# A change to a kernel

A Trainium2 kernel in Tile for eight cores. Each change is traced through the code before it is run; then its result is given, and at the end why.

## The inputs

From the reference program:

~~~python
D_MODEL = 1024
BATCH = 1
SEQ = 2048
DEPTH = 1
N_META = 16
RWKV_HEADS = 8
RWKV_HEAD_DIM = 64
RWKV_DIM = RWKV_HEADS * RWKV_HEAD_DIM
DECAY_LORA = 64
AAA_LORA = 64
GATE_LORA = 128
RWKV_GN_EPS = RWKV_HEAD_DIM * 1e-5
ATTN_Q_HEADS = 8
ATTN_KV_HEADS = 2
ATTN_HEAD_DIM = 64
ATTN_GROUP = ATTN_Q_HEADS // ATTN_KV_HEADS
ATTN_DIM = ATTN_Q_HEADS * ATTN_HEAD_DIM
KV_DIM = ATTN_KV_HEADS * ATTN_HEAD_DIM
WINDOW = 128
BLOCK = 128
REL_BUCKETS = 32
REL_MAX_EXACT = 16
REL_MAX_DIST = 128
D_FF = 2816
CONV_WIDTH = 3
NORM_EPS = 1e-6
MASK_VALUE = -1e30
RWKV_IN = 3 * RWKV_DIM + DECAY_LORA + AAA_LORA + GATE_LORA
ATTN_IN = ATTN_DIM + 2 * KV_DIM
IN_DIM = RWKV_IN + ATTN_IN
MIX_DIM = RWKV_DIM + ATTN_DIM
kernel_name = "hymba_rwkv7_swa_convffn_layer"
_first_inputs = setup_float32
_narrow_inputs = setup_float32
~~~

The reference program's inputs, by name, type and shape, before any split over the cores:

~~~text
x: bfloat16 [1, 2048, 1024]
meta_tokens: bfloat16 [16, 1024]
rel_bias: bfloat16 [32, 8]
norm1_w: bfloat16 [1, 1024]
w_in: bfloat16 [1, 1024, 2560]
shift_mu: bfloat16 [1, 1792]
decay_w0: bfloat16 [1, 512]
decay_up: bfloat16 [1, 64, 512]
aaa_a0: bfloat16 [1, 512]
aaa_up: bfloat16 [1, 64, 512]
gate_up: bfloat16 [1, 128, 512]
k_k: bfloat16 [1, 512]
k_a: bfloat16 [1, 512]
r_k: bfloat16 [1, 8, 64]
lnx_w: bfloat16 [1, 512]
lnx_b: bfloat16 [1, 512]
q_norm_w: bfloat16 [1, 64]
k_norm_w: bfloat16 [1, 64]
sinks: bfloat16 [1, 8]
w_out: bfloat16 [1, 1024, 1024]
norm2_w: bfloat16 [1, 1024]
w_up: bfloat16 [1, 1024, 5632]
conv_w: bfloat16 [1, 3, 5632]
conv_b: bfloat16 [1, 5632]
w_down: bfloat16 [1, 2816, 1024]
~~~

## The kernel

This version passes the check below. Parts that the changes do not touch are left out, as marked.

~~~python
import math
import numpy as np
import concourse.bass as bass
from concourse import mybir
from concourse.expressions import smax, smin
from concourse.libnrt import ArmIdentity
from concourse.replica_groups import get_dma_mask_from_physical
from concourse.kernels.custom_comms.mesh import tile_mesh_allgather_device
F32 = mybir.dt.float32
BF = mybir.dt.bfloat16
ACT = mybir.ActivationFunctionType
ALU = mybir.AluOpType
AX = mybir.AxisListType
GROUP = [list(range(8))]
T = 258
C = 43
NCH = 6
CA = 86
HALO = 128
MCOL = HALO + T
NU = 402
NEG = -1e30
WB = 304
WM = 624
def input_shard_spec():
    return {}
def _bf(a):
    import ml_dtypes
    return np.ascontiguousarray(np.asarray(a, np.float32).astype(ml_dtypes.bfloat16))
def _bucket(d):
    d = np.maximum(d, 0)
    df = np.maximum(d, 16).astype(np.float32)
    large = 16 + (np.log(df / np.float32(16)) / np.float32(math.log(8.0)) * np.float32(16)).astype(np.int32)
    large = np.minimum(large, 31)
    return np.where(d < 16, d, large)
def _consts():
    i128 = np.arange(128)
    cols = {}
    parts = []
    off = 0
    def add(name, arr):
        nonlocal off
        full = np.zeros((128, arr.shape[1]), np.float32)
        full[: arr.shape[0]] = arr
        cols[name] = (off, arr.shape[0], arr.shape[1])
        off += arr.shape[1]
        parts.append(full)
    add("ident", np.eye(128))
    blk = (i128[:, None] // 64 == i128[None] // 64).astype(np.float32)
# ... lines 50 to 54 left out
    t = np.arange(C)[None]
    def st2(m):
        full = np.zeros((128, m.shape[1]))
        full[0:C] = m
        full[64:64 + C] = m
        return full
# ... lines 61 to 84 left out
def kernel(tc, ins, outs):
    nc = tc.nc
    out = outs[0]
    V, S, G, PE = nc.vector, nc.scalar, nc.gpsimd, nc.tensor
    cols, carr, _ = _consts()
    NCC = carr.shape[1]
    const_d = nc.inline_tensor(_bf(carr), name="kconst")
# ... lines 92 to 94 left out
    flag_d = nc.inline_tensor(pc, name="kflag")
# ... lines 96 to 102 left out
    rst_d = nc.inline_tensor(_bf(rs_m.reshape(128, 4 * T)), name="krst")
    scr_b = nc.dram_tensor("scr_b", [8, WB + WM], BF)
    out_mine = nc.dram_tensor("out_mine", [T, 1024], BF)
    out_all = nc.dram_tensor("out_all", [8 * T, 1024], BF)
    pid = nc.partition_id()
# ... lines 108 to 110 left out
    with es:
        sb = es.enter_context(tc.sbuf_pool(name="sb", bufs=1))
        wp = es.enter_context(tc.sbuf_pool(name="wp", bufs=1))
# ... lines 114 to 116 left out
        ch1 = ch1s.enter_context(tc.sbuf_pool(name="ch1", bufs=1, reuse_waits="tile"))
        tmp = sb = nrms.enter_context(tc.sbuf_pool(name="nrm", bufs=1, reuse_waits="tile"))
        def P(dt=F32):
            return psp.tile([128, 512 if dt == F32 else 1024], dt, name="ps", tag="ps", bufs=5)
        def PA(dt=F32):
            return psp.tile([128, 512 if dt == F32 else 1024], dt, name="pa", tag="pa", bufs=3)
        def per(shape, dt, name):
            return sb.tile(shape, dt, name=name, tag=name, bufs=1)
        def pc1(shape, dt, name):
            return ch1.tile(shape, dt, name=name, tag=name, bufs=1)
        def keep(shape, dt, name):
            return sbp.tile(shape, dt, name=name, tag=name, bufs=1)
# ... lines 129 to 131 left out
        EPS = {1024e-6: 0, 64e-6: 1, 64 * 64e-5: 2}
        def rsq(o, i, eps, op):
            if op == ALU.max:
                S.activation(o, i, ACT.Abs_reciprocal_sqrt)
            else:
                S.activation(o, i, ACT.Abs_reciprocal_sqrt, bias=epsc[0:o.shape[0], EPS[eps]:EPS[eps] + 1])
        cst = keep([128, NCC], BF, "cst")
        nc.scalar.dma_start(cst[:], const_d[:, :])
        def K(name):
            o, p, w = cols[name]
            return cst[0:p, o:o + w]
        ident = K("ident")
        flag = keep([128, 2], F32, "flag")
        nc.gpsimd.dma_start(flag[:], flag_d[bass.ds(pid, 1), :, :].rearrange("a p c -> (a p) c"))
        rst = keep([128, 4 * T], BF, "rst")
        xr = [tmp.tile([128, 1024], BF, name=f"xr{i}", tag=f"xr{i}", bufs=1) for i in range(4)]
        h0 = smax(pid * T - 144, 0)
        m0 = smax(pid * T - 16, 0)
        mt16 = tmp.tile([16, 1024], BF, name="mt16", bufs=1)
        nc.sync.dma_start(xr[1][0:16, :], x[bass.ds(m0, 16), :])
        nc.sync.dma_start(xr[1][16:128, :], x[bass.ds(pid * T, 112), :])
        nc.sync.dma_start(mt16[:], ins["meta_tokens"][:, :])
        nc.sync.dma_start(xr[2][:], x[bass.ds(pid * T + 112, 128), :])
        nc.sync.dma_start(xr[3][0:2, :], x[bass.ds(pid * T + 240, 2), :])
        nc.sync.dma_start(xr[3][2:18, :], ins["meta_tokens"][:, :])
        nc.sync.dma_start(xr[0][:], x[bass.ds(h0, 128), :])
        wi = ins["w_in"][0].rearrange("(k p) n -> p k n", p=128)
        wic = [None] * 5
        for i in (3, 1, 0, 2, 4):
            wic[i] = wp.tile([128, 8, 512], BF, name=f"wi{i}", tag="w", bufs=6)
            nc.sync.dma_start(wic[i][:], wi[:, :, 512 * i:512 * i + 512])
        def w_in(k, a, b):
            i = a // 512
            return wic[i][:, k, a - 512 * i:b - 512 * i]
        vrow = tmp.tile([60, 128], BF, name="vrow", bufs=1)
        VR = {}
        r0 = 0
        for nm, n in (("shift_mu", 14), ("decay_w0", 4), ("aaa_a0", 4), ("k_k", 4), ("k_a", 4), ("r_k", 4),
                      ("lnx_w", 4), ("lnx_b", 4), ("norm1_w", 8), ("norm2_w", 8)):
            VR[nm] = r0
            src = ins[nm][0]
            if nm == "r_k":
                src = src.flatten()
            nc.scalar.dma_start(vrow[r0:r0 + n, :], src.rearrange("(n p) -> n p", p=128))
            r0 += n
        for nm in ("q_norm_w", "k_norm_w"):
            VR[nm] = r0
            for hh in range(2):
                nc.scalar.dma_start(vrow[r0:r0 + 1, 64 * hh:64 * hh + 64], ins[nm][0:1, :])
            r0 += 1
        crow = [tmp.tile([88, 128], BF, name=f"crow{i}", bufs=1) for i in range(2)]
        for i in range(2):
            nc.scalar.dma_start(crow[0][44 * i:44 * i + 44, :], ins["conv_w"][0, i].rearrange("(n p) -> n p", p=128))
        nc.scalar.dma_start(crow[1][0:44, :], ins["conv_w"][0, 2].rearrange("(n p) -> n p", p=128))
        nc.scalar.dma_start(crow[1][44:88, :], ins["conv_b"][0].rearrange("(n p) -> n p", p=128))
        lora = keep([128, 512], BF, "lora")
        nc.scalar.dma_start(lora[0:64, :], ins["decay_up"][0])
        nc.scalar.dma_start(lora[64:128, :], ins["aaa_up"][0])
        gup = keep([128, 512], BF, "gup")
        nc.scalar.dma_start(gup[:], ins["gate_up"][0])
        nc.scalar.dma_start(rst[:], rst_d[:, :])
        relb0 = per([33, 8], BF, "relb0")
        V.memset(relb0[32:33, :], 1.0)
        nc.scalar.dma_start(relb0[0:32, :], ins["rel_bias"][:, :])
        snk0 = per([128, 8], BF, "snk0")
        nc.scalar.dma_start(snk0[:], ins["sinks"][0:1, :].partition_broadcast(128))
        relb = per([33, 8], BF, "relb")
        snk = keep([128, 8], BF, "snk")
        for o_, i_ in ((relb, relb0), (snk, snk0)):
# ... lines 201 to 203 left out
        for i in range(2):
            woc.append(wp.tile([128, 8, 512], BF, name=f"wo{i}", tag="w", bufs=6))
# ... lines 206 to 208 left out
        for i in range(11):
            wt = wp.tile([128, 8, 2, 256], BF, name=f"wu{i}", tag="w", bufs=6)
# ... lines 211 to 213 left out
        vec = keep([128, 60], F32, "vec")
        ps = P(dt=BF)
        PE.transpose(ps[:, 0:60], vrow[:], ident[0:60, 0:60])
        V.tensor_copy(vec[:], ps[:, 0:60])
        cvec = keep([128, 176], F32, "cvec")
        for i in range(2):
            ps = P(dt=BF)
            PE.transpose(ps[:, 0:88], crow[i][:], ident[0:88, 0:88])
            V.tensor_copy(cvec[:, 88 * i:88 * i + 88], ps[:, 0:88])
        def vc(nm, i=0):
            o = VR[nm] + i
            return vec[:, o:o + 1]
        def vr(nm, n):
            return vec[:, VR[nm]:VR[nm] + n]
        omu = keep([128, 14], F32, "omu")
        V.tensor_scalar(omu[:], vr("shift_mu", 14), -1.0, 1.0, ALU.mult, ALU.add)
        w0h = keep([128, 8], F32, "w0h")
        V.tensor_scalar(w0h[:], vec[:, VR["decay_w0"]:VR["decay_w0"] + 8], 0.5, None, ALU.mult)
        kas = keep([128, 8], F32, "kas")
        V.tensor_scalar(kas[:, 0:4], vr("k_a", 4), 0.5, None, ALU.mult)
        V.tensor_scalar(kas[:, 4:8], vr("k_a", 4), -0.5, 1.0, ALU.mult, ALU.add)
        n32 = keep([128, 16], F32, "n32")
        V.tensor_scalar(n32[:], vec[:, VR["norm1_w"]:VR["norm1_w"] + 16], 32.0, None, ALU.mult)
        lw8 = keep([128, 4], F32, "lw8")
        V.tensor_scalar(lw8[:], vr("lnx_w", 4), 8.0, None, ALU.mult)
        kn8 = keep([128, 1], F32, "kn8")
        V.tensor_scalar(kn8[:], vc("k_norm_w"), 8.0, None, ALU.mult)
        snkn = keep([128, 8], F32, "snkn")
        V.tensor_scalar(snkn[:], snk[:], -1.0, None, ALU.mult)
        bv = tmp.tile([8, WB + WM], BF, name="bv", bufs=1)
        o_oh = cols["onehot"][0]
        for a, b in ((0, 512), (512, WB + WM)):
            ps = P()
            PE.matmul(ps[0:8, 0:b - a], relb[:], cst[0:33, o_oh + a:o_oh + b], start=True, stop=True)
            V.tensor_copy(bv[:, a:b], ps[0:8, 0:b - a])
        nc.gpsimd.dma_start(scr_b[:, :], bv[:])
        mtz = tmp.tile([16, 1024], BF, name="mtz", bufs=1)
# ... lines 251 to 253 left out
        uT = pc1([128, 8, NU], BF, "uT")
# ... lines 255 to 258 left out
        for i in (1, 2, 3, 0):
            n = rows[i]
            ssq = tmp.tile([128, 1], F32, name="ssq", tag="ssq", bufs=4)
            scr = tmp.tile([128, 1024], BF, name="scrx", tag="scrx", bufs=2)
            S.activation(scr[0:n, :], xr[i][0:n, :], ACT.Square, accum_out=ssq[0:n, :])
            rs = tmp.tile([128, 1], F32, name="rs", tag="rs", bufs=4)
            rsq(rs[0:n, :], ssq[0:n, :], 1024e-6, ALU.add)
            xn = tmp.tile([128, 1024], BF, name=f"xn{i}", tag=f"xn{i}", bufs=1)
            V.tensor_scalar(xn[0:n, :], xr[i][0:n, :], rs[0:n, :], None, ALU.mult)
            xs.append((i, xn))
        for i, xn in xs:
            n = rows[i]
            for kh in range(2):
# ... lines 272 to 275 left out
                V.tensor_tensor(uT[:, 4 * kh:4 * kh + 4, coff[i]:coff[i] + n], pv[:, :, 0:n],
                                n32[:, 4 * kh:4 * kh + 4].unsqueeze(2).to_broadcast([128, 4, n]), ALU.mult)
        for i in (1, 2, 3):
            n = 2 if i == 3 else 128
# ... lines 280 to 286 left out
        tmp = sb = e2s.enter_context(tc.sbuf_pool(name="e2", bufs=2, reuse_waits="tile"))
        pm = per([128, 14, T], BF, "pm")
        for m in (12, 13, 4, 5, 6, 7, 0, 1, 2, 3, 8, 9, 10, 11):
            ps = P()
# ... lines 291 to 293 left out
            tm = tmp.tile([128, T], F32, name="tm", tag="tm", bufs=3)
            S.activation(tm[:], ps[:, 1:T + 1], ACT.Copy, scale=omu[:, m:m + 1])
            V.scalar_tensor_tensor(pm[:, m, :], ps[:, 0:T], vc("shift_mu", m), tm[:], ALU.mult, ALU.add)
        rT, kT, vT = pm[:, 0:4, :], pm[:, 4:8, :], pm[:, 8:12, :]
        th_w = tmp.tile([128, T], BF, name="th_w", bufs=1)
        S.activation(th_w[0:64, :], pm[0:64, 12, :], ACT.Tanh)
        V.tensor_copy(th_w[64:128, :], pm[64:128, 12, :])
        sg = tmp.tile([128, T], BF, name="sg", bufs=1)
# ... lines 302 to 305 left out
        for i in range(4):
# ... lines 307 to 310 left out
            PE.matmul(ps[:, 0:T], lora[64:128, 128 * i:128 * i + 128], th_w[64:128, :], start=True, stop=True)
            S.activation(ta[:, i, :], ps[:, 0:T], ACT.Tanh, bias=w0h[:, 4 + i:5 + i], scale=0.5)
        gT = pc1([128, 4, T], BF, "gT")
        for i in range(4):
            ps = P()
            PE.matmul(ps[:, 0:T], gup[:, 128 * i:128 * i + 128], sg[:], start=True, stop=True)
            S.copy(gT[:, i, :], ps[:, 0:T])
        qn = pc1([128, 4, T], BF, "qn")
        for i in range(4):
# ... lines 320 to 323 left out
            q2 = tmp.tile([128, NU], BF, name="q2", tag="q2", bufs=1)
            S.activation(q2[:, 0:T], ps[:, 0:T], ACT.Square)
            qs = tmp.tile([128, NU], F32, name="qs", tag="qs", bufs=1)
# ... lines 327 to 329 left out
            rq = tmp.tile([128, NU], F32, name="rq", tag="rq", bufs=1)
            rsq(rq[:, 0:T], ps2[:, 0:T], 64e-6, ALU.add)
            V.tensor_tensor(qn[:, i, :], qs[:, 0:T], rq[:, 0:T], ALU.mult)
        kn = pc1([128, 2, NU], BF, "kn")
        wkd = per([128, 8, 2, 128], BF, "wkd")
        for dd in range(2):
            G.tensor_copy(wkd[:, :, :, 64 * dd:64 * dd + 64], wic[4][:, :, 256:384].rearrange("p k (g d) -> p k g d", g=2))
        for g in range(2):
# ... lines 338 to 340 left out
            q2 = tmp.tile([128, NU], BF, name="q2", tag="q2", bufs=1)
            S.activation(q2[:], ps[:, 0:NU], ACT.Square)
            qs = tmp.tile([128, NU], F32, name="qs", tag="qs", bufs=1)
# ... lines 344 to 346 left out
            rq = tmp.tile([128, NU], F32, name="rq", tag="rq", bufs=1)
            rsq(rq[:], ps2[:, 0:NU], 64e-6, ALU.add)
            V.tensor_tensor(kn[:, g, :], qs[:], rq[:], ALU.mult)
        vtok = []
        for j in range(3):
            if j < 2:
                uv = tmp.tile([128, 8, 102], BF, name="uv", tag="uv", bufs=1)
# ... lines 354 to 357 left out
            for (src, o, n) in ((uT, 86 * j, 128), (uv, 0, 102)):
# ... lines 359 to 361 left out
                vt = ch1.tile([128, 128], BF, name=f"vtok{j}{n}", tag=f"vtok{j}{n}", bufs=1)
                S.copy(vt[0:n, :], ps[0:n, 0:128])
                vtok.append(vt)
        f4 = lambda t_: t_.rearrange("p a b -> p (a b)")
        q4 = lambda t_: t_.rearrange("p a (c s) -> p a c s", c=NCH)
        CD = math.exp(-0.5) * 0.5
        lwt = tw
        V.tensor_scalar(f4(lwt), f4(tw), -CD, -CD, ALU.mult, ALU.add)
        cs = per([128, 4 * T], F32, "cs")
        V.tensor_tensor_scan(cs[:], rst[:], f4(lwt), 0.0, ALU.mult, ALU.add)
        cs4 = cs[:].rearrange("p (a c s) -> p a c s", a=4, c=NCH)
        ep = per([128, 4, NCH, C + 1], BF, "ep")
        V.memset(ep[:, :, :, 0:1], 1.0)
        Dend = pc1([128, 4, NCH], F32, "Dend")
        S.activation(Dend[:], cs4[:, :, :, C - 1], ACT.Exp)
        Dcu = pc1([128, 4 * NCH], F32, "Dcu")
        G.tensor_copy(Dcu[:].rearrange("p (c a) -> p c a", a=4), Dend[:].rearrange("p a c -> p c a"))
        em = per([128, 4, NCH, C], BF, "em")
        S.activation(em[:].rearrange("p a c s -> p (a c s)"), cs[:], ACT.Exp, scale=-1.0)
        S.activation(ep[:].rearrange("p a c s -> p (a c) s")[:, :, 1:C + 1], cs[:].rearrange("p (x s) -> p x s", s=C), ACT.Exp)
        kkr = per([128, 4, T], BF, "kkr")
        for i in range(4):
            V.tensor_scalar(kkr[:, i, :], kT[:, i, :], vc("k_k", i), None, ALU.mult)
        sq = tmp.tile([128, 4, T], BF, name="sq", tag="sq4", bufs=2)
        V.tensor_tensor(f4(sq[:]), f4(kkr[:]), f4(kkr[:]), ALU.mult)
        rn = per([128, 4, T], F32, "rn")
        for i in range(4):
            ps = P()
            PE.matmul(ps[:, 0:T], K("blk"), sq[:, i, :], start=True, stop=True)
            rsq(rn[:, i, :], ps[:, 0:T], 1e-24, ALU.max)
        kk = kkr
        V.scalar_tensor_tensor(f4(kk[:]), f4(rn[:]), 1e12, f4(kkr[:]), ALU.min, ALU.mult)
        SP = 21
        ARf = pc1([128, 4 * NCH * 2 * C + SP], BF, "AR")
        btf = pc1([128, 4 * T + SP], BF, "bt")
        ktf = pc1([128, 4 * T + SP], BF, "kt")
        bhf = pc1([128, 4 * T + SP], BF, "bh")
        khf = pc1([128, 4 * T + SP], BF, "kh_")
        for t_ in (ARf, btf, ktf, bhf, khf):
            G.memset(t_[:, t_.shape[1] - SP:], 0.0)
        AR = ARf[:, 0:8 * T].rearrange("p (a c x s) -> p a c x s", a=4, c=NCH, x=2)
        bt, kt, bh, kh_ = (t_[:, 0:4 * T].rearrange("p (a c s) -> p a c s", a=4, c=NCH) for t_ in (btf, ktf, bhf, khf))
        V.scalar_tensor_tensor(AR[:, :, :, 0, :].rearrange("p a c s -> p (a c) s"),
                               f4(kk[:]).rearrange("p (x s) -> p x s", s=C), -1.0,
                               ep[:, :, :, 0:C].rearrange("p a c s -> p (a c) s"), ALU.mult, ALU.mult)
        V.tensor_tensor(AR[:, :, :, 1, :], q4(rT), ep[:, :, :, 1:C + 1], ALU.mult)
        sga = tmp.tile([128, 4, T], BF, name="sga", tag="sq4", bufs=2)
        V.tensor_scalar(f4(sga[:]), f4(ta[:]), 0.5, 0.5, ALU.mult, ALU.add)
        V.tensor_tensor(f4(sga[:]), f4(sga[:]), f4(kk[:]), ALU.mult)
        V.tensor_tensor(btf[:, 0:4 * T], f4(sga[:]), em[:].rearrange("p a c s -> p (a c s)"), ALU.mult)
        k2 = per([128, 4, T], BF, "k2")
        for i in range(4):
            V.tensor_scalar(k2[:, i, :], ta[:, i, :], kas[:, i:i + 1], kas[:, 4 + i:5 + i], ALU.mult, ALU.add)
        V.tensor_tensor(f4(k2[:]), f4(k2[:]), f4(kT), ALU.mult)
        V.tensor_tensor(ktf[:, 0:4 * T], f4(k2[:]), em[:].rearrange("p a c s -> p (a c s)"), ALU.mult)
        Db = Dend[:].unsqueeze(3).to_broadcast([128, 4, NCH, C])
        V.tensor_tensor(bh, bt, Db, ALU.mult)
        V.tensor_tensor(kh_, kt, Db, ALU.mult)
        brk = tmp.tile([128, 4, T], BF, name="brk", tag="sq4", bufs=2)
        for i in range(4):
            V.scalar_tensor_tensor(brk[:, i, :], rT[:, i, :], vc("r_k", i), k2[:, i, :], ALU.mult, ALU.mult)
        bvl = pc1([128, 4, T], BF, "bvl")
        for i in range(4):
            ps = P()
            PE.matmul(ps[:, 0:T], K("blk"), brk[:, i, :], start=True, stop=True)
            V.tensor_tensor(bvl[:, i, :], ps[:, 0:T], vT[:, i, :], ALU.mult)
            V.tensor_scalar(bvl[:, i, :], bvl[:, i, :], vc("lnx_b", i), None, ALU.add)
        NU4 = 4 * NCH
        hs2 = [slice(0, 64), slice(64, 128)]
        hc2 = [slice(0, C), slice(64, 64 + C)]
        RHS = pc1([128, NU4, 128], BF, "RHS")
        tokl = {}
        for nm in ("bh", "kh", "v"):
            tokl[nm] = pc1([128, NU4, 64], BF, "tok_" + nm)
        pmf = f4(pm[:])
        for g in range(3):
            for q_i, nm in enumerate(("a", "v", "bh", "kh")):
                ps = P(dt=BF)
                pv = ps[:, 0:512].rearrange("p (u d) -> p u d", u=8)
                for i in range(8):
                    c, a = 2 * g + i // 4, i % 4
                    u = a * NCH + c
                    src, o = {"a": (ARf, 2 * u * C), "bh": (bhf, u * C), "kh": (khf, u * C), "v": (pmf, (8 + a) * T + C * c)}[nm]
                    for hs in hs2:
                        PE.transpose(pv[hs, i, :], src[hs, o:o + 64], ident[hs, hs])
                dst = RHS[:, 8 * g:8 * g + 8, 0:64] if nm == "a" else tokl[nm][:, 8 * g:8 * g + 8, :]
                if q_i % 2 == 0:
                    S.copy(dst, pv)
                else:
                    V.tensor_copy(dst, pv)
        AM = pc1([128, NU4, 5 * C], BF, "AM")
        e2s.close()
        tmp = sb = ch2s.enter_context(tc.sbuf_pool(name="ch2", bufs=2, reuse_waits="tile"))
# ... lines 455 to 457 left out
        for v in range(12):
            ps = PA()
            pv = ps[:, 0:10 * C].rearrange("p (w s) -> p w s", w=2)
            for w in range(2):
                un = 2 * v + w
                c, a = un // 4, un % 4
                u = a * NCH + c
                for hs in hs2:
                    ar = ARf[hs, 2 * u * C:2 * u * C + 2 * C]
                    PE.matmul(pv[hs, w, 0:2 * C], btf[hs, u * C:u * C + 64], ar, start=True, stop=True)
                    PE.matmul(pv[hs, w, 2 * C:4 * C], ktf[hs, u * C:u * C + 64], ar, start=True, stop=True)
                    PE.matmul(pv[hs, w, 4 * C:5 * C], ARf[hs, 2 * u * C:2 * u * C + 64], btf[hs, u * C:u * C + C], start=True, stop=True)
            V.tensor_tensor(AM[:, 2 * v:2 * v + 2, :], pv, K("maskA").unsqueeze(1).to_broadcast([128, 2, 5 * C]), ALU.mult)
        for g in range(3):
            ps = PA()
            pv = ps[:, :].rearrange("p (u d) -> p u d", u=8)
            for i in range(8):
                u = 8 * g + i
                for hs, hc in zip(hs2, hc2):
                    PE.matmul(pv[hs, i, :], AM[hc, u, 2 * C:2 * C + 64], tokl["v"][hc, u, :], start=True, stop=True)
# ... lines 478 to 481 left out
        XTf = [tmp.tile([128, 8 * C + SP], BF, name=f"XT{g}", tag=f"XT{g}", bufs=1) for g in range(3)]
        Yf = [tmp.tile([128, 8 * C + SP], BF, name=f"Y{g}", tag=f"Y{g}", bufs=1) for g in range(3)]
        X = [AM[:, 8 * g:8 * g + 8, 4 * C:5 * C] for g in range(3)]
        XT, Y1 = ([t_[:, 0:8 * C].rearrange("p (u s) -> p u s", u=8) for t_ in L] for L in (XTf, Yf))
# ... lines 486 to 492 left out
        for lv in range(1, 6):
            def mm8(L, R):
                ps = PA()
                pv = ps[:, 0:8 * C].rearrange("p (u s) -> p u s", u=8)
                for i in range(8):
                    for hs, hc in zip(hs2, hc2):
                        PE.matmul(pv[hs, i, :], L(hc, i), R[hc, i, :], start=True, stop=True)
                return pv
            for g in range(3):
                pv = mm8(lambda hc, i: AM[hc, 8 * g + i, 0:64], X[g])
                V.tensor_tensor(Y1[g], pv, bc8(mlev[:, lv, :]), ALU.mult)
                pv = mm8(lambda hc, i: Yf[g][hc, i * C:i * C + 64], XT[g])
                if lv < 5:
                    pv2 = mm8(lambda hc, i: XTf[g][hc, i * C:i * C + 64], Y1[g])
# ... lines 507 to 513 left out
        WZ = per([128, NU4, 128], BF, "WZ")
        for v in range(6):
            ps = PA()
            pv = ps[:, :].rearrange("p (u s) -> p u s", u=4)
            for i in range(4):
                u = 4 * v + i
                for hs, hc in zip(hs2, hc2):
                    PE.matmul(pv[hs, i, :], XTf[u // 8][hc, (u % 8) * C:(u % 8) * C + 64], RHS[hc, u, :], start=True, stop=True)
# ... lines 522 to 525 left out
        MU = per([128, NCH, 4, 128], BF, "MU")
        MT = per([128, NCH, 4, 64], BF, "MT")
        QT = per([128, NU4, C], BF, "QT")
        YL = per([128, NU4, C], BF, "YL")
        def bank4(w):
            ps = PA()
            return ps[:, 0:4 * w].rearrange("p (a d) -> p a d", a=4)
        def mm4(pv, L, R, **kw):
            for a in range(4):
                for hs in hs2:
                    PE.matmul(pv[hs, a, :], L[hs, a, :], R[hs, a, :], **(kw or dict(start=True, stop=True)))
# ... lines 537 to 553 left out
        PP = per([128, 3, 4, 128], BF, "PP")
        PT = per([128, 3, 4, 64], BF, "PT")
# ... lines 556 to 565 left out
        pv = bank4(128)
# ... lines 567 to 569 left out
        pv = bank4(128)
# ... lines 571 to 591 left out
        tmp = sb = ats.enter_context(tc.sbuf_pool(name="at", bufs=1, reuse_waits="tile"))
# ... lines 593 to 603 left out
        for j in range(3):
            qc = slice(CA * j, CA * j + CA)
            mx = tmp.tile([CA, 8], F32, name="mx", tag="mx", bufs=2)
# ... lines 607 to 622 left out
            nm_ = tmp.tile([CA, 8], F32, name="nm_", tag="nm_", bufs=2)
            V.scalar_tensor_tensor(nm_[:], mx[:], -1.0, snkn[0:CA, :], ALU.mult, ALU.min)
            den = tmp.tile([CA, 8], F32, name="den", tag="den", bufs=2)
            es_ = tmp.tile([CA, 8], F32, name="es_", tag="es_", bufs=2)
            V.tensor_tensor(mx[:], nm_[:], snk[0:CA, :], ALU.add)
            S.activation(es_[:], mx[:], ACT.Exp)
            Pb = tmp.tile([CA, 8, 230], BF, name="Pb", tag="Pb", bufs=2)
# ... lines 630 to 632 left out
            rden = tmp.tile([CA, 8], F32, name="rden", tag="rden", bufs=2)
            V.reciprocal(rden[:].rearrange("p (g x q) -> p g q x", g=2, q=2), den[:].rearrange("p (g q x) -> p g q x", g=2, q=2))
            pT = []
            for part, (o, n) in enumerate(((0, 128), (128, 102))):
# ... lines 637 to 640 left out
                pt = tmp.tile([128, 8, CA], BF, name=f"pT{part}", tag=f"pT{part}", bufs=2)
# ... lines 642 to 650 left out
            ob = tmp.tile([CA, 8, 64], BF, name="ob", tag="ob", bufs=2)
# ... lines 652 to 658 left out
        tmp = sb = ch2
# ... lines 660 to 694 left out
        for a in range(4):
            ps = P()
            PE.matmul(ps[:, 0:T], K("center"), yT[:, a, :], start=True, stop=True)
            y2 = tmp.tile([128, T], BF, name="y2", tag="y2", bufs=2)
            S.activation(y2[:], ps[:, 0:T], ACT.Square)
            yc = tmp.tile([128, T], F32, name="yc", tag="yc", bufs=2)
# ... lines 701 to 703 left out
            rv = tmp.tile([128, T], F32, name="rv", tag="rv", bufs=2)
# ... lines 705 to 712 left out
        tmp = sb = late
        w_dn = late.tile([128, 22, 1024], BF, name="w_dn")
# ... lines 715 to 718 left out
        s2 = tmp.tile([128, 8, T], BF, name="s2", bufs=1)
# ... lines 720 to 725 left out
        ps = P()
        for f in range(8):
            PE.matmul(ps[:, 0:T], K("ones"), s2[:, f, :], start=(f == 0), stop=(f == 7))
        rs2 = tmp.tile([128, T], F32, name="rs2", bufs=1)
# ... lines 730 to 737 left out
        V.memset(tails[:, 0, :], 0.0)
        def cw(t_, m):
            return cvec[:, 44 * t_ + m:44 * t_ + m + 1]
        for i in range(22):
            hc = []
            for m in (i, 22 + i):
# ... lines 744 to 746 left out
                hs_ = tmp.tile([128, T], BF, name="hs_", tag="hs_", bufs=4)
# ... lines 748 to 750 left out
                ac = tmp.tile([128, T - 2], BF, name="ac", tag="ac", bufs=4)
# ... lines 752 to 755 left out
            si = tmp.tile([128, T - 2], BF, name="si", tag="si", bufs=3)
# ... lines 757 to 771 left out
        NP = 4
        oT = per([128, 8, T], BF, "oT")
        fin = per([CA, NP, 3, 256], BF, "fin")
        recv = per([CA, NP, 7, 3, 256], BF, "recv")
        fin5 = fin[:].rearrange("p n j (b d) -> p n j b d", b=2)
        pas = {ArmIdentity(k, n=128).logical: ArmIdentity(k, n=128).pa for k in range(128)}
        with tc.collective(replica_groups=GROUP, shared_outs=[recv[:]], sems=NP) as cc:
            for f in range(8):
# ... lines 780 to 783 left out
                ps = P(dt=BF)
                pv = ps[0:CA, 0:384].rearrange("p (j d) -> p j d", j=3)
                for j in range(3):
                    PE.transpose(pv[:, j, :], oT[:, f, CA * j:CA * j + CA], ident)
                S.copy(fin5[:, f // 2, :, f % 2, :], pv)
# ... lines 789 to 805 left out
~~~

## The check

Each version is built for the chip and then run in the instruction-level simulator with its race detector on. The run must end, and the outputs must be finite and agree with the reference within bounds. A version can fail by a data race, a semaphore race, a deadlock, NaN or inf, wrong values, a read of memory that it has not written, or a refusal by the build. The simulator fills memory that was never written with NaN and refuses most reads of bytes that still belong to an earlier tile. Tile gives a tile its slot at its first write; tiles of one tag take their slots in the order in which the code first writes them, while other ready work may be reordered; a deadlock over slots is found when the kernel is built.

## Change 1, to the kernel above

~~~diff
--- before.py
+++ after.py
@@ -136,65 +136,68 @@
             else:
                 S.activation(o, i, ACT.Abs_reciprocal_sqrt, bias=epsc[0:o.shape[0], EPS[eps]:EPS[eps] + 1])
         cst = keep([128, NCC], BF, "cst")
-        nc.scalar.dma_start(cst[:], const_d[:, :])
+        NC1 = cols["J"][0]
         def K(name):
             o, p, w = cols[name]
             return cst[0:p, o:o + w]
         ident = K("ident")
-        flag = keep([128, 2], F32, "flag")
-        nc.gpsimd.dma_start(flag[:], flag_d[bass.ds(pid, 1), :, :].rearrange("a p c -> (a p) c"))
-        rst = keep([128, 4 * T], BF, "rst")
+        wi = ins["w_in"][0].rearrange("(k p) n -> p k n", p=128)
+        wic = [None] * 5
+        for i in (3, 1, 0, 2, 4):
+            wic[i] = wp.tile([128, 8, 512], BF, name=f"wi{i}", tag="w", bufs=6)
+        def w_in(k, a, b):
+            i = a // 512
+            return wic[i][:, k, a - 512 * i:b - 512 * i]
         xr = [tmp.tile([128, 1024], BF, name=f"xr{i}", tag=f"xr{i}", bufs=1) for i in range(4)]
         h0 = smax(pid * T - 144, 0)
         m0 = smax(pid * T - 16, 0)
         mt16 = tmp.tile([16, 1024], BF, name="mt16", bufs=1)
-        nc.sync.dma_start(xr[1][0:16, :], x[bass.ds(m0, 16), :])
+        nc.scalar.dma_start(cst[:, 0:NC1], const_d[:, 0:NC1])
+        nc.sync.dma_start(mt16[:], ins["meta_tokens"][:, :])
+        nc.sync.dma_start(xr[3][2:18, :], ins["meta_tokens"][:, :])
+        nc.scalar.dma_start(xr[1][0:16, :], x[bass.ds(m0, 16), :])
         nc.sync.dma_start(xr[1][16:128, :], x[bass.ds(pid * T, 112), :])
-        nc.sync.dma_start(mt16[:], ins["meta_tokens"][:, :])
+        flag = keep([128, 2], F32, "flag")
+        nc.scalar.dma_start(flag[:], flag_d[bass.ds(pid, 1), :, :].rearrange("a p c -> (a p) c"))
         nc.sync.dma_start(xr[2][:], x[bass.ds(pid * T + 112, 128), :])
-        nc.sync.dma_start(xr[3][0:2, :], x[bass.ds(pid * T + 240, 2), :])
-        nc.sync.dma_start(xr[3][2:18, :], ins["meta_tokens"][:, :])
+        nc.scalar.dma_start(xr[3][0:2, :], x[bass.ds(pid * T + 240, 2), :])
         nc.sync.dma_start(xr[0][:], x[bass.ds(h0, 128), :])
-        wi = ins["w_in"][0].rearrange("(k p) n -> p k n", p=128)
-        wic = [None] * 5
+        lora = keep([128, 512], BF, "lora")
+        gup = keep([128, 512], BF, "gup")
+        rst = keep([128, 4 * T], BF, "rst")
         for i in (3, 1, 0, 2, 4):
-            wic[i] = wp.tile([128, 8, 512], BF, name=f"wi{i}", tag="w", bufs=6)
             nc.sync.dma_start(wic[i][:], wi[:, :, 512 * i:512 * i + 512])
-        def w_in(k, a, b):
-            i = a // 512
-            return wic[i][:, k, a - 512 * i:b - 512 * i]
-        vrow = tmp.tile([60, 128], BF, name="vrow", bufs=1)
+        nc.scalar.dma_start(lora[0:64, :], ins["decay_up"][0])
+        nc.scalar.dma_start(lora[64:128, :], ins["aaa_up"][0])
+        nc.scalar.dma_start(rst[:], rst_d[:, :])
+        nc.scalar.dma_start(cst[:, NC1:], const_d[:, NC1:])
+        nc.scalar.dma_start(gup[:], ins["gate_up"][0])
+        vrow = [tmp.tile([34, 128], BF, name=f"vrow{i}", bufs=1) for i in range(2)]
         VR = {}
-        r0 = 0
-        for nm, n in (("shift_mu", 14), ("decay_w0", 4), ("aaa_a0", 4), ("k_k", 4), ("k_a", 4), ("r_k", 4),
-                      ("lnx_w", 4), ("lnx_b", 4), ("norm1_w", 8), ("norm2_w", 8)):
-            VR[nm] = r0
+        nv = [0, 0]
+        for nm, n, gi in (("norm1_w", 8, 0), ("shift_mu", 14, 0), ("decay_w0", 4, 0), ("aaa_a0", 4, 0), ("k_k", 4, 0),
+                          ("k_a", 4, 1), ("r_k", 4, 1), ("lnx_w", 4, 1), ("lnx_b", 4, 1), ("norm2_w", 8, 1)):
+            r0 = nv[gi]
+            VR[nm] = r0 + 34 * gi
             src = ins[nm][0]
             if nm == "r_k":
                 src = src.flatten()
-            nc.scalar.dma_start(vrow[r0:r0 + n, :], src.rearrange("(n p) -> n p", p=128))
-            r0 += n
+            nc.gpsimd.dma_start(vrow[gi][r0:r0 + n, :], src.rearrange("(n p) -> n p", p=128))
+            nv[gi] += n
         for nm in ("q_norm_w", "k_norm_w"):
-            VR[nm] = r0
+            VR[nm] = nv[1] + 34
             for hh in range(2):
-                nc.scalar.dma_start(vrow[r0:r0 + 1, 64 * hh:64 * hh + 64], ins[nm][0:1, :])
-            r0 += 1
-        crow = [tmp.tile([88, 128], BF, name=f"crow{i}", bufs=1) for i in range(2)]
-        for i in range(2):
-            nc.scalar.dma_start(crow[0][44 * i:44 * i + 44, :], ins["conv_w"][0, i].rearrange("(n p) -> n p", p=128))
-        nc.scalar.dma_start(crow[1][0:44, :], ins["conv_w"][0, 2].rearrange("(n p) -> n p", p=128))
-        nc.scalar.dma_start(crow[1][44:88, :], ins["conv_b"][0].rearrange("(n p) -> n p", p=128))
-        lora = keep([128, 512], BF, "lora")
-        nc.scalar.dma_start(lora[0:64, :], ins["decay_up"][0])
-        nc.scalar.dma_start(lora[64:128, :], ins["aaa_up"][0])
-        gup = keep([128, 512], BF, "gup")
-        nc.scalar.dma_start(gup[:], ins["gate_up"][0])
-        nc.scalar.dma_start(rst[:], rst_d[:, :])
+                nc.gpsimd.dma_start(vrow[1][nv[1]:nv[1] + 1, 64 * hh:64 * hh + 64], ins[nm][0:1, :])
+            nv[1] += 1
         relb0 = per([33, 8], BF, "relb0")
         V.memset(relb0[32:33, :], 1.0)
-        nc.scalar.dma_start(relb0[0:32, :], ins["rel_bias"][:, :])
+        nc.gpsimd.dma_start(relb0[0:32, :], ins["rel_bias"][:, :])
         snk0 = per([128, 8], BF, "snk0")
-        nc.scalar.dma_start(snk0[:], ins["sinks"][0:1, :].partition_broadcast(128))
+        nc.gpsimd.dma_start(snk0[:], ins["sinks"][0:1, :].partition_broadcast(128))
+        crow = [tmp.tile([88, 128], BF, name=f"crow{i}", bufs=1) for i in range(2)]
+        nc.gpsimd.dma_start(crow[0][:], ins["conv_w"][0, 0:2].rearrange("i (n p) -> (i n) p", p=128))
+        nc.gpsimd.dma_start(crow[1][0:44, :], ins["conv_w"][0, 2].rearrange("(n p) -> n p", p=128))
+        nc.gpsimd.dma_start(crow[1][44:88, :], ins["conv_b"][0].rearrange("(n p) -> n p", p=128))
         relb = per([33, 8], BF, "relb")
         snk = keep([128, 8], BF, "snk")
         for o_, i_ in ((relb, relb0), (snk, snk0)):
@@ -211,15 +214,12 @@
             for hh in range(2):
                 nc.sync.dma_start(wt[:, :, hh, :], wu[:, :, hh, 256 * i:256 * i + 256])
             wus.append(wt)
-        vec = keep([128, 60], F32, "vec")
-        ps = P(dt=BF)
-        PE.transpose(ps[:, 0:60], vrow[:], ident[0:60, 0:60])
-        V.tensor_copy(vec[:], ps[:, 0:60])
-        cvec = keep([128, 176], F32, "cvec")
+        vec = keep([128, 62], F32, "vec")
         for i in range(2):
+            n = nv[i]
             ps = P(dt=BF)
-            PE.transpose(ps[:, 0:88], crow[i][:], ident[0:88, 0:88])
-            V.tensor_copy(cvec[:, 88 * i:88 * i + 88], ps[:, 0:88])
+            PE.transpose(ps[:, 0:n], vrow[i][0:n, :], ident[0:n, 0:n])
+            V.tensor_copy(vec[:, 34 * i:34 * i + n], ps[:, 0:n])
         def vc(nm, i=0):
             o = VR[nm] + i
             return vec[:, o:o + 1]
@@ -233,20 +233,12 @@
         V.tensor_scalar(kas[:, 0:4], vr("k_a", 4), 0.5, None, ALU.mult)
         V.tensor_scalar(kas[:, 4:8], vr("k_a", 4), -0.5, 1.0, ALU.mult, ALU.add)
         n32 = keep([128, 16], F32, "n32")
-        V.tensor_scalar(n32[:], vec[:, VR["norm1_w"]:VR["norm1_w"] + 16], 32.0, None, ALU.mult)
+        V.tensor_scalar(n32[:, 0:8], vr("norm1_w", 8), 32.0, None, ALU.mult)
+        V.tensor_scalar(n32[:, 8:16], vr("norm2_w", 8), 32.0, None, ALU.mult)
         lw8 = keep([128, 4], F32, "lw8")
         V.tensor_scalar(lw8[:], vr("lnx_w", 4), 8.0, None, ALU.mult)
         kn8 = keep([128, 1], F32, "kn8")
         V.tensor_scalar(kn8[:], vc("k_norm_w"), 8.0, None, ALU.mult)
-        snkn = keep([128, 8], F32, "snkn")
-        V.tensor_scalar(snkn[:], snk[:], -1.0, None, ALU.mult)
-        bv = tmp.tile([8, WB + WM], BF, name="bv", bufs=1)
-        o_oh = cols["onehot"][0]
-        for a, b in ((0, 512), (512, WB + WM)):
-            ps = P()
-            PE.matmul(ps[0:8, 0:b - a], relb[:], cst[0:33, o_oh + a:o_oh + b], start=True, stop=True)
-            V.tensor_copy(bv[:, a:b], ps[0:8, 0:b - a])
-        nc.gpsimd.dma_start(scr_b[:, :], bv[:])
         mtz = tmp.tile([16, 1024], BF, name="mtz", bufs=1)
         V.tensor_scalar(mtz[:], mt16[:], flag[0:16, 0:1], None, ALU.mult)
         V.scalar_tensor_tensor(xr[1][0:16, :], xr[1][0:16, :], flag[0:16, 1:2], mtz[:], ALU.mult, ALU.add)
@@ -275,6 +267,20 @@
                     PE.transpose(pv[:, k, 0:n], xn[0:n, 128 * (4 * kh + k):128 * (4 * kh + k + 1)], ident[0:n, 0:n])
                 V.tensor_tensor(uT[:, 4 * kh:4 * kh + 4, coff[i]:coff[i] + n], pv[:, :, 0:n],
                                 n32[:, 4 * kh:4 * kh + 4].unsqueeze(2).to_broadcast([128, 4, n]), ALU.mult)
+        cvec = keep([128, 176], F32, "cvec")
+        for i in range(2):
+            ps = P(dt=BF)
+            PE.transpose(ps[:, 0:88], crow[i][:], ident[0:88, 0:88])
+            V.tensor_copy(cvec[:, 88 * i:88 * i + 88], ps[:, 0:88])
+        snkn = keep([128, 8], F32, "snkn")
+        V.tensor_scalar(snkn[:], snk[:], -1.0, None, ALU.mult)
+        bv = tmp.tile([8, WB + WM], BF, name="bv", bufs=1)
+        o_oh = cols["onehot"][0]
+        for a, b in ((0, 512), (512, WB + WM)):
+            ps = P()
+            PE.matmul(ps[0:8, 0:b - a], relb[:], cst[0:33, o_oh + a:o_oh + b], start=True, stop=True)
+            V.tensor_copy(bv[:, a:b], ps[0:8, 0:b - a])
+        nc.gpsimd.dma_start(scr_b[:, :], bv[:])
         for i in (1, 2, 3):
             n = 2 if i == 3 else 128
             for kh in range(2):
@@ -286,7 +292,10 @@
         nrms.close()
         tmp = sb = e2s.enter_context(tc.sbuf_pool(name="e2", bufs=2, reuse_waits="tile"))
         pm = per([128, 14, T], BF, "pm")
-        for m in (12, 13, 4, 5, 6, 7, 0, 1, 2, 3, 8, 9, 10, 11):
+        f4 = lambda t_: t_.rearrange("p a b -> p (a b)")
+        q4 = lambda t_: t_.rearrange("p a (c s) -> p a c s", c=NCH)
+        rT, kT, vT = pm[:, 0:4, :], pm[:, 4:8, :], pm[:, 8:12, :]
+        def proj(m):
             ps = P()
             for k in range(8):
                 PE.matmul(ps[:, 0:T + 1], w_in(k, 128 * m, 128 * m + 128), uT[:, k, HALO - 1:HALO + T],
@@ -294,7 +303,8 @@
             tm = tmp.tile([128, T], F32, name="tm", tag="tm", bufs=3)
             S.activation(tm[:], ps[:, 1:T + 1], ACT.Copy, scale=omu[:, m:m + 1])
             V.scalar_tensor_tensor(pm[:, m, :], ps[:, 0:T], vc("shift_mu", m), tm[:], ALU.mult, ALU.add)
-        rT, kT, vT = pm[:, 0:4, :], pm[:, 4:8, :], pm[:, 8:12, :]
+        proj(12)
+        proj(13)
         th_w = tmp.tile([128, T], BF, name="th_w", bufs=1)
         S.activation(th_w[0:64, :], pm[0:64, 12, :], ACT.Tanh)
         V.tensor_copy(th_w[64:128, :], pm[64:128, 12, :])
@@ -310,60 +320,6 @@
             ps = P()
             PE.matmul(ps[:, 0:T], lora[64:128, 128 * i:128 * i + 128], th_w[64:128, :], start=True, stop=True)
             S.activation(ta[:, i, :], ps[:, 0:T], ACT.Tanh, bias=w0h[:, 4 + i:5 + i], scale=0.5)
-        gT = pc1([128, 4, T], BF, "gT")
-        for i in range(4):
-            ps = P()
-            PE.matmul(ps[:, 0:T], gup[:, 128 * i:128 * i + 128], sg[:], start=True, stop=True)
-            S.copy(gT[:, i, :], ps[:, 0:T])
-        qn = pc1([128, 4, T], BF, "qn")
-        for i in range(4):
-            ps = P()
-            for k in range(8):
-                PE.matmul(ps[:, 0:T], w_in(k, 1792 + 128 * i, 1920 + 128 * i), uT[:, k, HALO:HALO + T],
-                          start=(k == 0), stop=(k == 7))
-            q2 = tmp.tile([128, NU], BF, name="q2", tag="q2", bufs=1)
-            S.activation(q2[:, 0:T], ps[:, 0:T], ACT.Square)
-            qs = tmp.tile([128, NU], F32, name="qs", tag="qs", bufs=1)
-            S.activation(qs[:, 0:T], ps[:, 0:T], ACT.Copy, scale=vc("q_norm_w"))
-            ps2 = P()
-            PE.matmul(ps2[:, 0:T], K("blk"), q2[:, 0:T], start=True, stop=True)
-            rq = tmp.tile([128, NU], F32, name="rq", tag="rq", bufs=1)
-            rsq(rq[:, 0:T], ps2[:, 0:T], 64e-6, ALU.add)
-            V.tensor_tensor(qn[:, i, :], qs[:, 0:T], rq[:, 0:T], ALU.mult)
-        kn = pc1([128, 2, NU], BF, "kn")
-        wkd = per([128, 8, 2, 128], BF, "wkd")
-        for dd in range(2):
-            G.tensor_copy(wkd[:, :, :, 64 * dd:64 * dd + 64], wic[4][:, :, 256:384].rearrange("p k (g d) -> p k g d", g=2))
-        for g in range(2):
-            ps = P()
-            for k in range(8):
-                PE.matmul(ps[:, 0:NU], wkd[:, k, g, :], uT[:, k, :], start=(k == 0), stop=(k == 7))
-            q2 = tmp.tile([128, NU], BF, name="q2", tag="q2", bufs=1)
-            S.activation(q2[:], ps[:, 0:NU], ACT.Square)
-            qs = tmp.tile([128, NU], F32, name="qs", tag="qs", bufs=1)
-            S.activation(qs[:], ps[:, 0:NU], ACT.Copy, scale=kn8[:])
-            ps2 = P()
-            PE.matmul(ps2[:, 0:NU], K("blk"), q2[:], start=True, stop=True)
-            rq = tmp.tile([128, NU], F32, name="rq", tag="rq", bufs=1)
-            rsq(rq[:], ps2[:, 0:NU], 64e-6, ALU.add)
-            V.tensor_tensor(kn[:, g, :], qs[:], rq[:], ALU.mult)
-        vtok = []
-        for j in range(3):
-            if j < 2:
-                uv = tmp.tile([128, 8, 102], BF, name="uv", tag="uv", bufs=1)
-                G.tensor_copy(uv[:, :, 0:86], uT[:, :, 86 * j + 128:86 * j + 214])
-                G.tensor_copy(uv[:, :, 86:102], uT[:, :, MCOL:NU])
-            else:
-                uv = uT[:, :, 300:NU]
-            for (src, o, n) in ((uT, 86 * j, 128), (uv, 0, 102)):
-                ps = P()
-                for k in range(8):
-                    PE.matmul(ps[0:n, 0:128], src[:, k, o:o + n], w_in(k, 2432, 2560), start=(k == 0), stop=(k == 7))
-                vt = ch1.tile([128, 128], BF, name=f"vtok{j}{n}", tag=f"vtok{j}{n}", bufs=1)
-                S.copy(vt[0:n, :], ps[0:n, 0:128])
-                vtok.append(vt)
-        f4 = lambda t_: t_.rearrange("p a b -> p (a b)")
-        q4 = lambda t_: t_.rearrange("p a (c s) -> p a c s", c=NCH)
         CD = math.exp(-0.5) * 0.5
         lwt = tw
         V.tensor_scalar(f4(lwt), f4(tw), -CD, -CD, ALU.mult, ALU.add)
@@ -379,6 +335,13 @@
         em = per([128, 4, NCH, C], BF, "em")
         S.activation(em[:].rearrange("p a c s -> p (a c s)"), cs[:], ACT.Exp, scale=-1.0)
         S.activation(ep[:].rearrange("p a c s -> p (a c) s")[:, :, 1:C + 1], cs[:].rearrange("p (x s) -> p x s", s=C), ACT.Exp)
+        for m in (4, 5, 6, 7, 0, 1, 2, 3, 8, 9, 10, 11):
+            proj(m)
+        gT = pc1([128, 4, T], BF, "gT")
+        for i in range(4):
+            ps = P()
+            PE.matmul(ps[:, 0:T], gup[:, 128 * i:128 * i + 128], sg[:], start=True, stop=True)
+            S.copy(gT[:, i, :], ps[:, 0:T])
         kkr = per([128, 4, T], BF, "kkr")
         for i in range(4):
             V.tensor_scalar(kkr[:, i, :], kT[:, i, :], vc("k_k", i), None, ALU.mult)
@@ -426,6 +389,53 @@
             PE.matmul(ps[:, 0:T], K("blk"), brk[:, i, :], start=True, stop=True)
             V.tensor_tensor(bvl[:, i, :], ps[:, 0:T], vT[:, i, :], ALU.mult)
             V.tensor_scalar(bvl[:, i, :], bvl[:, i, :], vc("lnx_b", i), None, ALU.add)
+        qn = pc1([128, 4, T], BF, "qn")
+        for i in range(4):
+            ps = P()
+            for k in range(8):
+                PE.matmul(ps[:, 0:T], w_in(k, 1792 + 128 * i, 1920 + 128 * i), uT[:, k, HALO:HALO + T],
+                          start=(k == 0), stop=(k == 7))
+            q2 = tmp.tile([128, NU], BF, name="q2", tag="q2", bufs=1)
+            S.activation(q2[:, 0:T], ps[:, 0:T], ACT.Square)
+            qs = tmp.tile([128, NU], F32, name="qs", tag="qs", bufs=1)
+            S.activation(qs[:, 0:T], ps[:, 0:T], ACT.Copy, scale=vc("q_norm_w"))
+            ps2 = P()
+            PE.matmul(ps2[:, 0:T], K("blk"), q2[:, 0:T], start=True, stop=True)
+            rq = tmp.tile([128, NU], F32, name="rq", tag="rq", bufs=1)
+            rsq(rq[:, 0:T], ps2[:, 0:T], 64e-6, ALU.add)
+            V.tensor_tensor(qn[:, i, :], qs[:, 0:T], rq[:, 0:T], ALU.mult)
+        kn = pc1([128, 2, NU], BF, "kn")
+        wkd = per([128, 8, 2, 128], BF, "wkd")
+        for dd in range(2):
+            G.tensor_copy(wkd[:, :, :, 64 * dd:64 * dd + 64], wic[4][:, :, 256:384].rearrange("p k (g d) -> p k g d", g=2))
+        for g in range(2):
+            ps = P()
+            for k in range(8):
+                PE.matmul(ps[:, 0:NU], wkd[:, k, g, :], uT[:, k, :], start=(k == 0), stop=(k == 7))
+            q2 = tmp.tile([128, NU], BF, name="q2", tag="q2", bufs=1)
+            S.activation(q2[:], ps[:, 0:NU], ACT.Square)
+            qs = tmp.tile([128, NU], F32, name="qs", tag="qs", bufs=1)
+            S.activation(qs[:], ps[:, 0:NU], ACT.Copy, scale=kn8[:])
+            ps2 = P()
+            PE.matmul(ps2[:, 0:NU], K("blk"), q2[:], start=True, stop=True)
+            rq = tmp.tile([128, NU], F32, name="rq", tag="rq", bufs=1)
+            rsq(rq[:], ps2[:, 0:NU], 64e-6, ALU.add)
+            V.tensor_tensor(kn[:, g, :], qs[:], rq[:], ALU.mult)
+        vtok = []
+        for j in range(3):
+            if j < 2:
+                uv = tmp.tile([128, 8, 102], BF, name="uv", tag="uv", bufs=1)
+                G.tensor_copy(uv[:, :, 0:86], uT[:, :, 86 * j + 128:86 * j + 214])
+                G.tensor_copy(uv[:, :, 86:102], uT[:, :, MCOL:NU])
+            else:
+                uv = uT[:, :, 300:NU]
+            for (src, o, n) in ((uT, 86 * j, 128), (uv, 0, 102)):
+                ps = P()
+                for k in range(8):
+                    PE.matmul(ps[0:n, 0:128], src[:, k, o:o + n], w_in(k, 2432, 2560), start=(k == 0), stop=(k == 7))
+                vt = ch1.tile([128, 128], BF, name=f"vtok{j}{n}", tag=f"vtok{j}{n}", bufs=1)
+                S.copy(vt[0:n, :], ps[0:n, 0:128])
+                vtok.append(vt)
         NU4 = 4 * NCH
         hs2 = [slice(0, 64), slice(64, 128)]
         hc2 = [slice(0, C), slice(64, 64 + C)]
@@ -442,8 +452,8 @@
                     c, a = 2 * g + i // 4, i % 4
                     u = a * NCH + c
                     src, o = {"a": (ARf, 2 * u * C), "bh": (bhf, u * C), "kh": (khf, u * C), "v": (pmf, (8 + a) * T + C * c)}[nm]
-                    for hs in hs2:
-                        PE.transpose(pv[hs, i, :], src[hs, o:o + 64], ident[hs, hs])
+                    for hs, hc in zip(hs2, hc2):
+                        PE.transpose(pv[hc, i, :], src[hs, o:o + C], ident[hs, hs])
                 dst = RHS[:, 8 * g:8 * g + 8, 0:64] if nm == "a" else tokl[nm][:, 8 * g:8 * g + 8, :]
                 if q_i % 2 == 0:
                     S.copy(dst, pv)
@@ -462,11 +472,11 @@
                 un = 2 * v + w
                 c, a = un // 4, un % 4
                 u = a * NCH + c
-                for hs in hs2:
+                for hs, hc in zip(hs2, hc2):
                     ar = ARf[hs, 2 * u * C:2 * u * C + 2 * C]
-                    PE.matmul(pv[hs, w, 0:2 * C], btf[hs, u * C:u * C + 64], ar, start=True, stop=True)
-                    PE.matmul(pv[hs, w, 2 * C:4 * C], ktf[hs, u * C:u * C + 64], ar, start=True, stop=True)
-                    PE.matmul(pv[hs, w, 4 * C:5 * C], ARf[hs, 2 * u * C:2 * u * C + 64], btf[hs, u * C:u * C + C], start=True, stop=True)
+                    PE.matmul(pv[hc, w, 0:2 * C], btf[hs, u * C:u * C + C], ar, start=True, stop=True)
+                    PE.matmul(pv[hc, w, 2 * C:4 * C], ktf[hs, u * C:u * C + C], ar, start=True, stop=True)
+                    PE.matmul(pv[hc, w, 4 * C:5 * C], ARf[hs, 2 * u * C:2 * u * C + C], btf[hs, u * C:u * C + C], start=True, stop=True)
             V.tensor_tensor(AM[:, 2 * v:2 * v + 2, :], pv, K("maskA").unsqueeze(1).to_broadcast([128, 2, 5 * C]), ALU.mult)
         for g in range(3):
             ps = PA()
@@ -474,7 +484,7 @@
             for i in range(8):
                 u = 8 * g + i
                 for hs, hc in zip(hs2, hc2):
-                    PE.matmul(pv[hs, i, :], AM[hc, u, 2 * C:2 * C + 64], tokl["v"][hc, u, :], start=True, stop=True)
+                    PE.matmul(pv[hc, i, :], AM[hc, u, 2 * C:3 * C], tokl["v"][hc, u, :], start=True, stop=True)
             S.copy(RHS[:, 8 * g:8 * g + 8, 64:128], pv)
         bc8 = lambda t_: t_.unsqueeze(1).to_broadcast([128, 8, C])
         i43 = K("i43")
@@ -496,14 +506,14 @@
                 pv = ps[:, 0:8 * C].rearrange("p (u s) -> p u s", u=8)
                 for i in range(8):
                     for hs, hc in zip(hs2, hc2):
-                        PE.matmul(pv[hs, i, :], L(hc, i), R[hc, i, :], start=True, stop=True)
+                        PE.matmul(pv[hc, i, :], L(hc, i), R[hc, i, :], start=True, stop=True)
                 return pv
             for g in range(3):
-                pv = mm8(lambda hc, i: AM[hc, 8 * g + i, 0:64], X[g])
+                pv = mm8(lambda hc, i: AM[hc, 8 * g + i, 0:C], X[g])
                 V.tensor_tensor(Y1[g], pv, bc8(mlev[:, lv, :]), ALU.mult)
-                pv = mm8(lambda hc, i: Yf[g][hc, i * C:i * C + 64], XT[g])
+                pv = mm8(lambda hc, i: Yf[g][hc, i * C:i * C + C], XT[g])
                 if lv < 5:
-                    pv2 = mm8(lambda hc, i: XTf[g][hc, i * C:i * C + 64], Y1[g])
+                    pv2 = mm8(lambda hc, i: XTf[g][hc, i * C:i * C + C], Y1[g])
                     S.copy(XT[g], pv)
                     if g == 0:
                         V.tensor_copy(X[g], pv2)
@@ -518,7 +528,7 @@
             for i in range(4):
                 u = 4 * v + i
                 for hs, hc in zip(hs2, hc2):
-                    PE.matmul(pv[hs, i, :], XTf[u // 8][hc, (u % 8) * C:(u % 8) * C + 64], RHS[hc, u, :], start=True, stop=True)
+                    PE.matmul(pv[hc, i, :], XTf[u // 8][hc, (u % 8) * C:(u % 8) * C + C], RHS[hc, u, :], start=True, stop=True)
             if v % 2 == 0:
                 S.copy(WZ[:, 4 * v:4 * v + 4, :], pv)
             else:
@@ -776,16 +786,20 @@
         fin5 = fin[:].rearrange("p n j (b d) -> p n j b d", b=2)
         pas = {ArmIdentity(k, n=128).logical: ArmIdentity(k, n=128).pa for k in range(128)}
         with tc.collective(replica_groups=GROUP, shared_outs=[recv[:]], sems=NP) as cc:
+            def emit(f):
+                ps = P(dt=BF)
+                pv = ps[0:CA, 0:384].rearrange("p (j d) -> p j d", j=3)
+                for j in range(3):
+                    PE.transpose(pv[:, j, :], oT[:, f, CA * j:CA * j + CA], ident)
+                S.copy(fin5[:, f // 2, :, f % 2, :], pv)
             for f in range(8):
                 ps = P()
                 for k in range(22):
                     PE.matmul(ps[:, 0:T], w_dn[:, k, 128 * f:128 * f + 128], act[:, k, :], start=(k == 0), stop=(k == 21))
                 V.tensor_tensor(oT[:, f, :], ps[:, 0:T], h2[:, f, :], ALU.add)
-                ps = P(dt=BF)
-                pv = ps[0:CA, 0:384].rearrange("p (j d) -> p j d", j=3)
-                for j in range(3):
-                    PE.transpose(pv[:, j, :], oT[:, f, CA * j:CA * j + CA], ident)
-                S.copy(fin5[:, f // 2, :, f % 2, :], pv)
+                if f:
+                    emit(f - 1)
+            emit(7)
             for arm in tc.SwitchCoreId([mybir.EngineType.Pool, mybir.EngineType.SP], n=128):
                 rank = arm.logical % 8
                 root = pas[arm.logical - rank]
~~~

### Trace

1. Hunks in order.
 - cst is loaded in two DMAs split at `NC1 = cols["J"][0]`. The `wic` tile() calls move up. Two x loads move from the sync queue to the scalar queue, and flag moves from gpsimd to scalar; the lora, rst and gup loads stay on scalar, in another place in the code.
 - vrow becomes two [34,128] tiles, loaded on gpsimd. crow[0] becomes one DMA.
 - vec becomes [128,62], filled by two transposes. n32 is written in two halves.
 - cvec, snkn, bv and the scr_b store move after the uT transposes.
 - The projection becomes `proj(m)`: 12 and 13 first, then the decay chain, then the other twelve. gT, qn, kn and vtok move later; f4 and q4 move earlier.
 - The token transposes, the AM products, the AM·v product, mm8 and the WZ matmuls write `pv[hc]` (43 rows) where they wrote `pv[hs]` (64 rows).
 - The output transposes become `emit(f - 1)`, one trip behind.

2. Constants. Does every column of cst have a writer? `cst[:, 0:NC1]` and `cst[:, NC1:]` tile the width, and both come before any reader in code. Tile orders the readers behind them. _consts is partly left out, so which names lie past J is not visible, but both halves are written whatever the split.

3. Vectors. Group 0 counts 8+14+4+4+4 = 34 rows. Group 1 counts 4+4+4+4+8 = 24, plus q_norm and k_norm, giving 26. VR for group 1 starts at 34, so k_norm_w sits at column 34+25 = 59. The trips write vec[:,0:34] and vec[:,34:60]. Columns 60 and 61 stay unwritten, and the highest read is 59. w0h reads eight columns from decay_w0 = 8+14 = 22, through 29, which is decay_w0 then aaa_a0, as before. n32 now takes norm1 (0..7) and norm2 (34+16 = 50..57) separately, which matches the split of the two names. `vrow[i][0:n, :]` with n = 34 and 26 reads written rows only.

4. crow[0]: `"i (n p) -> (i n) p"` on a [2,5632] slice. The i stride is 5632 = 44·128, so (i n) is one uniform step of 128 over 88 rows. This is the same layout as the two removed DMAs.

5. Loads onto xr. Rows 0:16 and 16:128 of xr[1] come from two queues into disjoint rows, as do 0:2 and 2:18 of xr[3]. Tile generates the waits for readers. Register-based offsets on the scalar queue rest on pid, whose following lines are left out; nothing printed refuses them.

6. Slots of tag "w", bufs=6. First writes remain 3,1,0,2,4, then wo0, wo1 and the wu tiles. wo1 needs one of the six slots to come free. Of wic[3] (columns 1536..2047) the readers are proj(12), proj(13) and q trips i = 0,1. q now comes after bvl. Could this close a cycle? q needs uT, vec, the `blk` constant and PSUM, whose producers stand before the wo DMA on sync or sit on other queues. bvl needs pm, ta and lora, none of them behind wo1 on sync. So this closes no cycle.

7. Moved decay chain. `lwt = tw` is read after tw is written in the loop over i. rst is loaded, cs follows, and ep, em and Dend come from cs. None of them reads pm columns other than 12 and 13. kkr reads kT after `for m in (4, 5, 6, 7, ...)`; AR reads rT (m 0..3) and bvl reads vT (8..11) later still. The sq4 tiles keep the order sq, sga, brk. q2, qs and rq keep their order too. bv is still allocated before `nrms.close()`.

8. Token transposes, first trip: g = 0, nm = "a". `ps = P(dt=BF)` takes a fresh tile in one of five ps slots, and `pv = ps[:, 0:512]` covers all 128 partitions. For i = 0: c = 0, a = 0, u = 0, src = ARf, o = 0. `PE.transpose(pv[hc, i, :], src[hs, o:o + C], ident[hs, hs])` has an input of 64 partitions by 43 columns and an output of 43 partitions by 64 columns. With hc2 = [0:43, 64:107], the rows written are 0..42 and 64..106. For i = 7: c = 1, a = 3, u = 19, o = 2·19·43 = 1634, and the same rows are written. Over all eight i, all 512 columns are covered, but rows 43..63 and 107..127 of pv get no write at all.

9. Then `S.copy(dst, pv)` runs, since q_i = 0, with `dst = RHS[:, 0:8, 0:64]`. Both operands span partitions 0..127. Does something else write rows 43..63 of this tile? Between `ps = P(dt=BF)` and the copy the printed code has only the transposes. Before the change the output was `pv[hs]` from 64 source columns, and the SP = 21 padding existed so that o+64 stays inside the tile: 43+21 = 64 rows. That covered the whole half, and the new slice does not.

10. Could the quadrant rule fill those rows? The Trainium skill's PSUM page says that on the inactive partitions of a written quadrant the data are untouched. So rows 43..63 keep what the previous tile of the slot left, for example a vtok product. The new tile never wrote those bytes; they still belong to the earlier tile, and the simulator refuses such a read. No later consumer needs those rows, since AM·v and WZ read `[hc, ...]`, but the copy's read itself is the violation.

11. Same pattern elsewhere. nm = "v", a middle trip such as g = 1, and the last, g = 2 with "kh", all copy full pv; V.tensor_copy does it for odd q_i. The AM product `V.tensor_tensor(AM[:, 2 * v:2 * v + 2, :], pv, ...)` reads 128 rows from a PA tile with 86 written. The AM·v copy `S.copy(RHS[..., 64:128], pv)`, mm8 consumers such as `V.tensor_tensor(Y1[g], pv, ...)`, and the WZ copies repeat it. The first met is step 9.

12. emit. f = 0 skips, f = 1 emits 0, f = 7 emits 6, then emit(7) runs. Each oT[:, f] is written before its transposes, and at 86 output rows `pv = ps[0:CA]` reads exactly what was written. This one is sound.

13. Weighing. The reordering and the DMA regrouping hold up under the counts. The fault in steps 8 to 10 lies on every schedule and does not depend on hidden lines: a full 128-partition PSUM read after writes to only 86 partitions. It should be met at the first `S.copy(dst, pv)` or its V twin, as a read of bytes not written by that tile, ahead of any wrong value or NaN in an output. A simulator that let stale finite rows through would leave the results untouched, which is the remaining chance of a pass.

Verdict before the run: it reads memory that it has not written, or goes out of bounds (chance of passing: 8 in 100).

### Result

The version read memory that it had not written, or went out of bounds.

~~~text
concourse.bass_interp.WorkerFailure: Worker process crashed during simulation: 1 (exit code 1), 2 (exit code 1), 3 (exit code 1), 4 (exit code 1), 5 (exit code 1), 6 (exit code 1), 7 (exit code 1), 8 (exit code 1)
Worker 1 raised RuntimeError: Attempt to read data for psum tensor pa_1087 (id: 85) accessed memory that's partially uninitialized
(The other workers' errors are in this exception's `raised`, and on stderr.)
~~~

## Why change 1 failed

Another version passed the same check. Against the failing version:

~~~diff
--- before.py
+++ after.py
@@ -453,12 +453,19 @@
                     u = a * NCH + c
                     src, o = {"a": (ARf, 2 * u * C), "bh": (bhf, u * C), "kh": (khf, u * C), "v": (pmf, (8 + a) * T + C * c)}[nm]
                     for hs, hc in zip(hs2, hc2):
-                        PE.transpose(pv[hc, i, :], src[hs, o:o + C], ident[hs, hs])
+                        PE.transpose(pv[hs, i, :], src[hs, o:o + 64], ident[hs, hs])
                 dst = RHS[:, 8 * g:8 * g + 8, 0:64] if nm == "a" else tokl[nm][:, 8 * g:8 * g + 8, :]
                 if q_i % 2 == 0:
                     S.copy(dst, pv)
                 else:
                     V.tensor_copy(dst, pv)
+        hb = [PA() for _ in range(3)]
+        for t_ in hb:
+            V.memset(t_[:], 0.0)
+        hb_n = [0]
+        def PH():
+            hb_n[0] += 1
+            return hb[hb_n[0] % 3]
         AM = pc1([128, NU4, 5 * C], BF, "AM")
         e2s.close()
         tmp = sb = ch2s.enter_context(tc.sbuf_pool(name="ch2", bufs=2, reuse_waits="tile"))
@@ -466,7 +473,7 @@
         G.tensor_tensor(Dd[:].rearrange("p c a d -> p (c a) d"), K("i64s").unsqueeze(1).to_broadcast([128, NU4, 64]),
                         Dcu[:].unsqueeze(2).to_broadcast([128, NU4, 64]), ALU.mult)
         for v in range(12):
-            ps = PA()
+            ps = PH()
             pv = ps[:, 0:10 * C].rearrange("p (w s) -> p w s", w=2)
             for w in range(2):
                 un = 2 * v + w
@@ -479,7 +486,7 @@
                     PE.matmul(pv[hc, w, 4 * C:5 * C], ARf[hs, 2 * u * C:2 * u * C + C], btf[hs, u * C:u * C + C], start=True, stop=True)
             V.tensor_tensor(AM[:, 2 * v:2 * v + 2, :], pv, K("maskA").unsqueeze(1).to_broadcast([128, 2, 5 * C]), ALU.mult)
         for g in range(3):
-            ps = PA()
+            ps = PH()
             pv = ps[:, :].rearrange("p (u d) -> p u d", u=8)
             for i in range(8):
                 u = 8 * g + i
@@ -502,7 +509,7 @@
             V.tensor_tensor(XT[g], AM[:, us, 0:C], bc8(K("mlev0T")), ALU.mult)
         for lv in range(1, 6):
             def mm8(L, R):
-                ps = PA()
+                ps = PH()
                 pv = ps[:, 0:8 * C].rearrange("p (u s) -> p u s", u=8)
                 for i in range(8):
                     for hs, hc in zip(hs2, hc2):
@@ -523,7 +530,7 @@
                     S.copy(XT[g], pv)
         WZ = per([128, NU4, 128], BF, "WZ")
         for v in range(6):
-            ps = PA()
+            ps = PH()
             pv = ps[:, :].rearrange("p (u s) -> p u s", u=4)
             for i in range(4):
                 u = 4 * v + i
~~~

The message names a `pa` tensor, so the failing read is in a `PA()` tile; the exact site is likely the AM product, the first printed user after the change. There `ps = PA()`, then matmuls write `pv[hc, w, ...]` with `hc2 = [slice(0, C), slice(64, 64 + C)]`. That is rows 0..42 and 64..106, 86 of 128. `V.tensor_tensor(AM[:, 2 * v:2 * v + 2, :], pv, ...)` then reads all 128, so 42 rows (43..63 and 107..127) were not written. Before the change, 64 columns of the stationary operand gave 64 rows per half, via the `SP` padding.

The rule is in the message: the simulator refuses a read of partially uninitialized memory. The AM·v, mm8 and WZ sites read the same way.

The repair takes three `PA()` tiles, runs `V.memset(t_[:], 0.0)` over each, and rotates them through `PH()`. The 42 rows then hold zeros, which makes the reads defined. The token transposes go back to 64 rows.

Harm on a chip is not settled. By the Trainium skill, untouched partitions keep old data; the printed matmul consumers of AM, `XTf` and RHS take `hc` rows only, but later users of WZ, AM and `tokl` are left out. Not run.

The trace in hindsight. The forecast was right. Step 8's row count decided it, and step 11 extended it to the `PA()` tiles, where the message lies. Steps 11 and 13 are false on place: "The first met is step 9" and "met at the first `S.copy(dst, pv)`" name a `ps` tile; the message names `pa_1087`. Whether the `ps` reads are refused at all stays open: those slots had already been written on all 128 partitions by `proj`. Step 10's "the simulator refuses such a read" is not shown for `ps` by this message, but it fits the check, which refuses most reads of bytes that still belong to an earlier tile. Its "No later consumer needs those rows" rested on left-out lines. Step 13's "would leave the results untouched" is unsupported too: it takes the unwritten rows for stale finite ones, where the message reports uninitialized bytes, and it rests on the same left-out lines. The passing version has neither kind of read: its transposes write 64 rows per half, and its `PH()` tiles are zeroed first.

To carry over. When a change narrows the rows that matmuls or transposes write in a PSUM tile, compare those rows with the partitions the evacuating copy or multiply reads, at every site that uses the tile.
